# A change to a kernel

A Trainium2 kernel in raw Bass for eight cores. Each change is traced through the code before it is run; then its result is given, and at the end why.

## The inputs

From the reference program:

~~~python
D_MODEL = 1024
BATCH = 8
SEQ = 2048
DEPTH = 4
DEC_BATCH = 128
DEC_SEQ = 4
PAST_LEN = 16384
PAGE_SIZE = 128
EPS = 1e-6
N_A = (DEPTH + 1) // 2
N_B = DEPTH // 2
CHUNK = 128
D_V = 2 * D_MODEL
H_A = 8
HD_A = D_V // H_A
POOL_WINDOWS = (2, 4, 8, 16)
N_POOL_GROUPS = len(POOL_WINDOWS)
GD_B = D_MODEL // N_POOL_GROUPS
POOL_BUF = max(POOL_WINDOWS) - 1
D_FF = 2816
CONV_W = 3
kernel_name = "hybrid_gmlp_pool_convffn_step"
def setup_inputs(seed: int = 0) -> dict:
    key = jax.random.key(seed)
    ks = jax.random.split(key, 20)
    f32 = jnp.float32
    nrm = lambda k, shape, s: jax.random.normal(k, shape, f32) * s
    return {
        "x_prompt": nrm(ks[0], (BATCH, SEQ, D_MODEL), 1.0),
        "x_sample": nrm(ks[1], (DEC_BATCH, DEC_SEQ, D_MODEL), 1.0),
        "state_pool": nrm(ks[2], (N_B, DEC_BATCH, POOL_BUF, D_MODEL), 1.0),
        "state_ffn_conv": nrm(ks[3], (DEPTH, DEC_BATCH, CONV_W - 1, D_FF), 0.5),
        "norm_mix": 1.0 + nrm(ks[4], (DEPTH, D_MODEL), 0.05),
        "norm_ffn": 1.0 + nrm(ks[5], (DEPTH, D_MODEL), 0.05),
        "norm_final": 1.0 + nrm(ks[6], (D_MODEL,), 0.05),
        "w_in_a": nrm(ks[7], (N_A, D_MODEL, 2 * D_V), D_MODEL ** -0.5),
        "g_v_a": 1.0 + nrm(ks[8], (N_A, D_V), 0.05),
        "w_s_a": nrm(ks[9], (N_A, H_A, CHUNK, CHUNK), CHUNK ** -0.5),
        "b_s_a": 1.0 + nrm(ks[10], (N_A, H_A, CHUNK), 0.05),
        "w_out_a": nrm(ks[11], (N_A, D_V, D_MODEL), D_V ** -0.5),
        "w_pool_b": nrm(ks[12], (N_B, N_POOL_GROUPS, GD_B, GD_B), GD_B ** -0.5),
        "scale_b": 1.0 + nrm(ks[13], (N_B, D_MODEL), 0.1),
        "w_gate": nrm(ks[14], (DEPTH, D_MODEL, D_FF), D_MODEL ** -0.5),
        "w_val": nrm(ks[15], (DEPTH, D_MODEL, D_FF), D_MODEL ** -0.5),
        "conv_w": nrm(ks[16], (DEPTH, CONV_W, D_FF), CONV_W ** -0.5),
        "conv_b": nrm(ks[17], (DEPTH, D_FF), 0.01),
        "w_down": nrm(ks[18], (DEPTH, D_FF, D_MODEL), D_FF ** -0.5),
    }
~~~

## The kernel

This version passes the check below. Parts that the changes do not touch are left out, as marked.

~~~python
import numpy as np
from contextlib import ExitStack
import concourse.bass as bass
import concourse.mybir as mybir
from concourse.bass_utils import run_bass_kernel_spmd
F32 = mybir.dt.float32
BF16 = mybir.dt.bfloat16
I32 = mybir.dt.int32
AF = mybir.ActivationFunctionType
ALU = mybir.AluOpType
N_CORES = 8
D = 1024
# ... lines 13 to 15 left out
SEQ = 2048
NSEQ = 16
NG = 2
NP = 1024
NS = 32
NT = NP + NS
TB = [0, 384, 768, 1056]
TW = [384, 384, 288]
KC = 8
FC = 22
# ... lines 26 to 35 left out
def cols(tt):
    return slice(TB[tt], TB[tt + 1])
# ... lines 38 to 45 left out
class Plan:
# ... lines 47 to 49 left out
        self.num = {}
        self.ready = {}
# ... lines 52 to 65 left out
    def up(self, sig, key=None, by=1):
        self.value[sig] = self.value.get(sig, 0) + by
        self.num[sig, key] = self.value[sig]
        return sig, self.value[sig]
    def job(self, name, cost=0.0, **f):
        j = Job(name, f)
        self.jobs.append(j)
        self.clock += cost
        return j
    def at(self, t, fn):
        self.later.append((t, self.nlater, fn))
        self.nlater += 1
        self.later.sort(key=lambda x: (x[0], x[1]))
    def after(self, d, fn):
        self.at(self.clock + d, fn)
# ... lines 81 to 107 left out
        self.stream.append(dict(key=key, name=name, idx=idx, c0=c0, cw=cw, nk=nk, nb=nk * cw * 2))
# ... lines 109 to 120 left out
            u["sem"] = f"d_ring{self.pos % NRS}"
# ... lines 122 to 139 left out
def make_plan():
    p = Plan()
    up, after, at = p.up, p.after, p.at
    stg_free = [None, None, None]
    for g in range(NG):
        for l in range(DEPTH):
            j = l // 2
            if l % 2 == 0:
                for u in range(4):
                    p.unit(("U", g, l, u), "w_in_a", j, u * 512, 512, KC)
                for u in range(4):
                    p.unit(("V", g, l, u), "w_in_a", j, DV + u * 512, 512, KC)
                for q in range(4):
                    p.unit(("O", g, l, q), "w_out_a", j, q * 256, 256, EC)
            else:
                p.unit(("P", g, l), "w_pool_b", j, 0, 256, KC)
            for u in range(6):
                cw = min(512, DFF - u * 512)
                p.unit(("G", g, l, u), "w_gate", l, u * 512, cw, KC)
                p.unit(("A", g, l, u), "w_val", l, u * 512, cw, KC)
            for dc in range(KC):
                p.unit(("D", g, l, dc), "w_down", l, dc * 128, 128, FC)
    def load_x(g, c):
        buf, k = ("xq", c - 3) if g == 0 and 3 <= c < 6 else ("xs", c % 3)
        p.job("load_x", g=g, c=c, buf=buf, k=k)
        up(f"d_{buf}{k}", (g, c), 16)
    def x_in(g, c, alone=False):
        j = p.job("x_in", 1.15, g=g, c=c, alone=alone)
        up("xt", (g, c))
        p.give(j, p.oldest_pair())
        if alone:
            up("xsq", (g, c))
            return j
        up("xTb", (g, c))
# ... lines 174 to 179 stand in the diff
        p.given_back(j.banks, p.ready["xT", j["g"], j["c"]])
    def y_turn(g, c, sid):
        k = c % 3
        free = stg_free[k] if g + 1 < NG else None
        j = p.job("y_turn", 1.0, g=g, c=c, sid=sid, free=free, k0=0)
        up("yt", (g, c))
        p.give(j, p.oldest_pair())
        y_leave(g, c, j)
# ... lines 188 to 196 left out
    def y_last(sid, stats):
# ... lines 198 to 204 left out
        for j in lo:
            p.held.difference_update(j.banks)
            hi = p.job("y_turn", 0.1, g=NG - 1, c=j["c"], sid=sid, free=None, k0=KC - 1)
            hi.banks = j.banks
            up("yt", (NG - 1, j["c"]))
            y_leave(NG - 1, j["c"], hi)
        y_turn(NG - 1, 8, sid)
    def tok_stats(sid, tt, toks, groups, own):
        j = p.job("tok_stats", 0.15 * len(toks), sid=sid, tt=tt, toks=toks, groups=groups, own=own)
        up("tok", (sid, tt))
# ... lines 215 to 217 left out
            up("yrs", (sid, tt))
            return
        p.given_back(j.banks, up("tokin", (sid, tt)))
        up("nws", (sid, tt))
    def norm_steps(sid, to, tt, gidx, dcs, done, of_x=False):
# ... lines 223 to 229 stand in the diff
            up("ssq", (sid, tt))
            box.append(b)
        def s2():
            p.job("rstd", sid=sid, tt=tt, bank=box[0])
            p.held.remove(box[0])
            p.given_back(box, up("ln", (sid, tt)))
            up("rstd", (sid, tt))
        def s3(i):
            p.job("hn", sid=sid, to=to, tt=tt, gidx=gidx, k0=2 * i, of_x=sid[1] if of_x else None)
            up("hn", (to, 2 * i, tt))
            p.ready[to, tt] = up("hn", (to, 2 * i + 1, tt))
# ... lines 241 to 243 left out
    def x_norm(g, to, tt):
        return ("x", g), to, tt, 0, range(KC)
    def x_done(to, tt):
        return lambda: p.tags.add(("h", to, tt))
    def std_norm(sid, to, tt, gidx, d0, dcs, done, of_x=False):
        s1, s2, s3 = norm_steps(sid, to, tt, gidx, dcs, done, of_x)
        after(d0, s1)
        after(d0 + 1.5, s2)
        for i in range(3):
            after(d0 + 3.8 + 1.6 * i, lambda i=i: s3(i))
        after(d0 + 8.6, lambda: s3(3))
    def residual(sid, dc, tt, sq, pl=None):
        up("res", (sid, dc, tt))
        if sq and 2 <= dc < 7:
            up("fold", (sid, dc - 1, tt))
        if sq:
            up("sq", (sid, dc, tt))
        if sq == "last":
            up("yg", (sid, dc, tt))
        if sq == "pool":
            up("xg", (sid, dc, tt))
    def pool_tile(g, l, sid, tt, done):
# ... lines 266 to 269 left out
        def stats():
            toks = [(i, c * 128, span(c)[1]) for i, c in enumerate(chunks)]
            if tt == 2:
                toks.append((3, NP - 15, 47))
            tok_stats(sid, tt, toks, [(128, 0, 3)] if tt < 2 else [(128, 0, 2), (NS, 2, 3), (47, 3, 4)], False)
            if tt == 2:
                p.job("h47", sid=sid, l=l)
                up("h47", sid)
# ... lines 278 to 282 left out
        def hist():
# ... lines 284 to 286 left out
            if tt == 1:
                jb = p.job("hist", 0.4, sid=sid)
                up("hist", sid)
                p.give(jb, [p.oldest()])
                p.given_back(jb.banks, up("pmB", sid))
            if tt == 2:
                after(6.0, rows)
        def rows():
            jb = p.job("rows", 1.7, g=g, j=j, sid=sid, free=stg_free[1])
            up("rows", sid)
# ... lines 297 to 299 left out
        def o(q):
            for ec in (2 * q, 2 * q + 1):
                jb = p.job("po", 0.3, g=g, j=j, l=l, sid=sid, psid=psid, ec=ec, tt=tt)
                up("po", (sid, ec, tt))
                p.give(jb, [p.oldest()])
                p.given_back(jb.banks, up("res", (psid, ec, tt)))
                up("sq", (psid, ec, tt))
            if q == 3 and tt == 2:
                p.release(("P", g, l), ("po", p.num["po", (sid, 7, 2)]))
# ... lines 309 to 311 left out
            if q == 3:
                std_norm(psid, sid + 1, tt, 4 + l, 2.0, range(KC), done)
        after(2.5, stats)
        for i, (c, h) in enumerate([(c, h) for h in range(2) for c in chunks]):
            after(8.0 + 1.0 * i, lambda c=c, h=h: z(c, h))
        after(13.1, hist)
        for q in range(4):
            after(16.0 + 1.8 * q, lambda q=q: o(q))
    def tile_done(g, l, sid, tt, nxt):
        done = lambda: p.tags.add(("h", sid + 1, tt))
        if nxt == "final":
            cs = range(3 * tt, 3 * tt + 3)
            stats = lambda: tok_stats(sid, tt, [(i, c * 128, span(c)[1]) for i, c in enumerate(cs)], [(128, 0, 3)] if tt < 2 else [(128, 0, 2), (NS, 2, 3)], True)
            if g + 1 == NG and tt == 2:
                after(0.0, lambda: y_last(sid, stats))
# ... lines 327 to 339 stand in the diff
                for i in range(4):
                    after(21.5 + 1.4 * i, lambda i=i: s3(i))
            else:
                for c in cs:
                    after(1.3 + 2.0 * (c % 3), lambda c=c: y_turn(g, c, sid))
# ... lines 345 to 351 left out
    def conv_load(g, l):
        p.job("conv_load", g=g, l=l, n=ncv[0])
# ... lines 354 to 361 left out
    def conv_out(g, l, sid):
        free = [(f"d_cout{ci}", p.value.get(f"d_cout{ci}", 0)) for ci in range(3)]
        j = p.job("conv_out", 0.7, g=g, l=l, sid=sid, free=free)
# ... lines 365 to 375 left out
    def pvd_turn():
        j = p.job("pvd_turn", 0.0)
# ... lines 378 to 390 left out
    def one(name, sig, by=1):
# ... lines 392 to 412 left out
    def gmlp(g, l, sid):
# ... lines 414 to 490 left out
        def stat_samp():
            jb = p.job("stat_samp", 0.3, sid=sid)
            up("samp", sid)
# ... lines 494 to 503 left out
        after(2.4, stat_samp)
        after(5.0, lambda: s_part(7))
        after(14.0, s_last)
        after(9.5, v_out)
        after(3.0, lambda: conv_load(g, l))
        after(20.0, conv_turn)
        for half in range(2):
            for tt in range(3):
                for dc in range(4 * half, 4 * half + 4):
# ... lines 513 to 515 left out
                    jb = p.job("o", TW[tt] / 150.0, u=u, sid=sid, dc=dc, tt=tt)
# ... lines 517 to 519 left out
                    p.given_back(jb.banks, ("res", p.num["res", (sid, dc, tt)]))
# ... lines 521 to 525 left out
    def ffn(g, l, sid, nxt):
        if l % 2:
            steps = [(fc, tt) for us in ((0, 1), (2,), (3,), (4,), (5,)) for tt in range(3) for u in us for fc in range(4 * u, min(4 * u + 4, FC))]
        else:
            steps = [(fc, tt) for tts in ((0, 1), (2,)) for u in (0, 1) for tt in tts for fc in range(4 * u, 4 * u + 4)]
            steps += [(fc, tt) for u in range(2, 6) for tt in range(3) for fc in range(4 * u, min(4 * u + 4, FC))]
        vbank = {}
        if nxt == "final":
            def ahead():
# ... lines 535 to 542 stand in the diff
            p.require(("h", sid, tt))
            ug, ua = p.ensure(("G", g, l, fc // 4)), p.ensure(("A", g, l, fc // 4))
            gb = p.oldest()
            p.held.add(gb)
            ab = p.oldest()
            p.held.add(ab)
            vbank[i] = ab
            jb = p.job("gate", (TW[tt] + (2 if tt else 0)) / 300.0, u=ug, g=g, l=l, sid=sid, i=i, fc=fc, tt=tt)
# ... lines 551 to 553 left out
            jv = p.job("val", TW[tt] / 300.0, u=ua, sid=sid, i=i, fc=fc, tt=tt)
            s = up("val", (sid, i))
            p.give(jv, [ab])
            if tt == 2 and (fc % 4 == 3 or fc == FC - 1):
# ... lines 558 to 563 left out
        def prod(i):
# ... lines 565 to 568 left out
            p.num["mTt", (sid, tt)] = p.num["mT", (sid, i)]
# ... lines 570 to 578 left out
        after(4.0, lambda: conv_out(g, l, sid))
        if g == NG - 1:
            after(12.0, lambda: prompt_out(l, sid))
        if nxt == "pool":
            after(6.0, lambda: conv_load(g, l + 1))
            after(30.0, conv_turn)
        if nxt == "final":
            p.job("warm", sid=sid)
            up("warm", sid)
        sq = {"final": "fin" if g + 1 < NG else "last", "std": "std", "pool": "pool"}[nxt]
# ... lines 589 to 591 left out
        for dc, tt in order:
# ... lines 593 to 664 left out
    sid = 0
# ... lines 666 to 674 left out
def build_program():
# ... lines 676 to 680 left out
    x_prompt = din("x_prompt", [SEQ, D])
    x_sample = din("x_sample", [NSEQ * 4, D])
# ... lines 683 to 711 left out
    num, ready = plan.num, plan.ready
    def at(sig, key=None):
        return sig, num[sig, key]
    es = ExitStack()
    with es:
# ... lines 717 to 721 left out
        def alloc(name, shape, dt, off=None):
            nb = int(np.prod(shape[1:])) * (4 if dt in (F32, I32) else 2)
            if off is None:
                off = cursor[0]
                cursor[0] = al(off + nb)
            assert off + nb <= base + ARENA_BYTES, (name, off + nb - base, ARENA_BYTES)
            return nc.alloc_sbuf_tensor_at(name, list(shape), dt, offset=off), off, al(off + nb)
        xT, _, _ = alloc("xT", [128, KC, NT], F32)
        ring, _, _ = alloc("ring", [128, RING // 2], BF16)
        ident, _, _ = alloc("ident", [128, 128], F32)
        maskT, _, _ = alloc("maskT", [128, 128], F32)
        onesb, _, _ = alloc("onesb", [128, 128], BF16)
        epsb, _, _ = alloc("epsb", [128, 1], F32)
        pvd, _, _ = alloc("pvd", [128, KC, 12], F32)
        pvf, _, _ = alloc("pvf", [128, FC, 16], F32)
        msmf, _, _ = alloc("msmf", [128, 8, 32], F32)
        msmp, _, _ = alloc("msmp", [128, 8, 32], BF16)
        brow, _, _ = alloc("brow", [128, 2, 8, 32], BF16)
        browM, _, _ = alloc("browM", [128, 2, 512], BF16)
        band, _, _ = alloc("band", [128, 4, BANDW], BF16)
        zl, _, _ = alloc("zl", [128, 2, D], BF16)
        convhist, _, _ = alloc("convhist", [128, DEPTH, FC, 2], F32)
        rstd, _, _ = alloc("rstd", [128, NT], F32)
        stg, _, _ = alloc("stg", [128, 2, D], F32)
        vstat, _, _ = alloc("vstat", [128, 4, 4], F32)
        nwt, _, _ = alloc("nwt", [128, 2], F32)
        ASb, o_ASb, _ = alloc("ASb", [128, FC, 8, 6], F32)
        ysx, _, _ = alloc("ysx", [128, D], F32, o_ASb)
        cin, _, _ = alloc("cin", [128, 3, 128], F32)
        cout, _, _ = alloc("cout", [128, 3, 128], F32)
        junk, _, _ = alloc("junk", [128, 1024], BF16)
        nws, _, _ = alloc("nws", [128, 3, 4], F32)
        hB, _, e_hB = alloc("hB", [128, KC, NT], BF16, cursor[0])
        UB, _, e_UB = alloc("UB", [128, EC, NT], BF16, e_hB)
        gvb, _, e_gvb = alloc("gvb", [128, DV], F32, e_UB)
        wsf, _, e_wsf = alloc("wsf", [128, 8, 128], F32, e_gvb)
        wsp, _, e_wsp = alloc("wsp", [128, 2, 8 * 128], BF16, e_wsf)
        vsb, _, e_vsb = alloc("vsb", [128, DV], F32, e_wsp)
        vb, _, e_vb = alloc("vb", [128, 2, DV], BF16, e_vsb)
        sel, _, e_sel = alloc("sel", [128, 4, 32], F32, e_vb)
        gvs, _, _ = alloc("gvs", [128, 512], F32, e_sel)
        mT, _, e_mT = alloc("mT", [128, FC, NT], BF16, e_hB)
        cb, _, e_cb = alloc("cb", [128, 4, 384], F32, e_mT)
        cst, _, _ = alloc("cst", [128, FC * 16], F32, e_mT)
        sqb, _, e_sqb = alloc("sqb", [128, 2, KC, 384], BF16, e_cb)
        h47, _, e_h47 = alloc("h47", [128, KC, 47], F32, e_sqb)
# ... lines 768 to 773 stand in the diff
        def sq_of(tt, kc, own):
            if own:
                return hB[:, kc, cols(tt)]
            if tt == 2 and kc < 2:
                return sqx[:, kc, :]
# ... lines 779 to 784 stand in the diff
                return xs[0:n, c % 3, :]
            return ysx[0:n, :] if c % 3 == 2 else stg[0:n, c % 3, :]
        psum = es.enter_context(nc.psum_tensor("psum", [128, 4096], F32))
        def bank(b, c0=0, c1=512):
            return psum[:, b * 512 + c0: b * 512 + c1]
        def pair(b, n=1024):
            return psum[:, b * 512:b * 512 + n]
        sem = {s: es.enter_context(nc.semaphore("s_" + s)) for s in plan.value}
# ... lines 793 to 798 left out
            def wait_ge(self, sig, value):
                if self.seen.get(sig, 0) < value:
                    self.h.wait_ge(sem[sig], value)
                    self.seen[sig] = value
# ... lines 803 to 807 left out
        def tensor_program():
# ... lines 809 to 813 left out
            def x_in(j):
                g, c = j["g"], j["c"]
                n = span(c)[1]
                name, k = xs_slot(g, c)
                pe.wait_ge(*at(f"d_{name}{k}", (g, c)))
                pe.wait_ge(*at("d_ident"))
                bank_free(j)
                pv = pair(j.banks[0]).rearrange("p (k c) -> p k c", c=128)
                for kc in range(KC):
                    i = tr(pv[:, kc, 0:n], xbuf[name][0:n, k, kc * 128:(kc + 1) * 128], ident[0:n, 0:n])
                i.then_inc(sem["xt"], 1)
            def y_turn(j):
                g, c = j["g"], j["c"]
                col0, n = span(c)
                if g + 1 < NG:
                    pe.wait_ge(*at("res", (j["sid"], 7, c // 3)))
                else:
                    pe.wait_ge(*at("yg", (j["sid"], 7, c // 3)))
                bank_free(j)
                pv = pair(j.banks[0])
                for kc in range(j["k0"], KC):
                    i = tr(pv[0:n, kc * 128:(kc + 1) * 128], xT[:, kc, col0:col0 + n], ident[:])
                i.then_inc(sem["yt"], 1)
            def y_lo(j):
                c = j["c"]
                col0, n = span(c)
                pe.wait_ge(*at("yg", (j["sid"], KC - 2, c // 3)))
# ... lines 841 to 844 left out
            def tok_stats(j):
# ... lines 846 to 848 left out
                pe.wait_ge(*at("sq", (sid, 7, tt)))
# ... lines 850 to 854 left out
                ins.then_inc(sem["tok"], 1)
            def ssq(j):
# ... lines 857 to 860 left out
                pe.wait_ge(*j["src"])
# ... lines 862 to 865 left out
            def pvd_turn(j):
# ... lines 867 to 888 left out
            def conv_out(j):
# ... lines 890 to 894 left out
            def prompt_out(j):
                pe.wait_ge("mT", num["mTt", (j["sid"], 2)])
# ... lines 897 to 907 left out
            def u(j):
                tt, ec = j["tt"], j["ec"]
                w = wview(j["u"])
                pe.wait_ge(*ready[j["sid"], tt])
# ... lines 912 to 917 left out
            def v(j):
                c, h = j["c"], j["h"]
                col0, n = span(c)
                pe.wait_ge(*ready[j["sid"], c // 3])
# ... lines 922 to 929 left out
            def v_samp(j):
                pe.wait_ge(*ready[j["sid"], 2])
# ... lines 932 to 937 left out
            def stat_samp(j):
# ... lines 939 to 943 left out
                i.then_inc(sem["samp"], 1)
# ... lines 945 to 979 left out
            def gate(j):
# ... lines 981 to 984 left out
                pe.wait_ge(*ready[j["sid"], tt])
# ... lines 986 to 999 left out
            def d_lo(j):
                dc, tt = j["dc"], j["tt"]
                w = wview(j["u"])
                pe.wait_ge("mT", num["mTt", (j["sid"], tt)])
# ... lines 1004 to 1007 left out
            def d(j):
                dc, tt = j["dc"], j["tt"]
                w = wview(j["u"])
                pe.wait_ge("mT", num["mTt", (j["sid"], tt)])
# ... lines 1012 to 1020 left out
            def z(j):
# ... lines 1022 to 1028 left out
                for q in range(2):
                    for cc in range(2):
                        kc = 4 * h + 2 * q + cc
                        i = mm(bank(j.banks[0], q * 256, (q + 1) * 256)[0:n, :], lhsT=hB[:, kc, col0:col0 + n], rhs=w[:, kc, :], start=(cc == 0), stop=(cc == 1))
                i.then_inc(sem["z"], 1)
            def hist(j):
# ... lines 1035 to 1040 left out
                i.then_inc(sem["hist"], 1)
            def rows(j):
                pe.wait_ge(*at("h47", j["sid"]))
                bank_free(j)
                b = j.banks[0]
                for kc in range(KC):
                    i = tr(psum[0:47, b * 512 + kc * 128:b * 512 + (kc + 1) * 128], h47[:, kc, :], ident[:])
                i.then_inc(sem["rows"], 1)
            def po(j):
                g, jj, ec, tt, sid = j["g"], j["j"], j["ec"], j["tt"], j["sid"]
                wpv = wview(plan.units["P", g, j["l"]])
                gi, c0 = ec // 2, 3 * tt
                mms = []
                if tt > 0:
                    mms.append((0, 16, z_rows(c0 - 1, ec), band[:, gi, 128:144]))
                elif g > 0:
                    pe.wait_ge(*at("zl", jj))
                    mms.append((0, 16, zl[:, jj, ec * 128:(ec + 1) * 128], band[:, gi, 128:144]))
                for c in range(c0, min(c0 + 3, 8)):
                    wd = 144 if (c < c0 + 2 and c < 7) else 128
                    b0 = 144 if (g == 0 and c == 0) else 0
                    mms.append(((c - c0) * 128, wd, z_rows(c, ec), band[:, gi, b0:b0 + wd]))
                    if b0:
                        mms.append((0, 16, z_rows(c, ec), band[:, gi, 288:304]))
                if tt == 2:
                    pe.wait_ge(*at("pmB", sid))
                    mms.append((256, NS, z_rows(8, ec), band[0:NS, gi, 336:336 + NS]))
                    for cc in range(2):
                        mms.append((256, NS, wpv[:, 2 * gi + cc, (ec % 2) * 128:(ec % 2 + 1) * 128], pmB[:, 2 * gi + cc, :]))
                pe.wait_ge(*at("d_band"))
                pe.wait_ge(*at("zc", (sid, c0 + 2, ec // 4)))
# ... lines 1072 to 1074 left out
                i.then_inc(sem["po"], 1)
            work = dict(x_in=x_in, y_turn=y_turn, y_lo=y_lo, tok_stats=tok_stats, ssq=ssq, pvd_turn=pvd_turn, pvf_turn=pvf_turn, conv_turn=conv_turn,
                        conv_out=conv_out, prompt_out=prompt_out, ws_turn=ws_turn, u=u, v=v, v_samp=v_samp, stat_samp=stat_samp, s=s, o=o, gate=gate, val=val,
                        d_lo=d_lo, d=d, z=z, hist=hist, rows=rows, po=po)
            for j in plan.jobs:
                if j.name in work:
                    work[j.name](j)
        def scalar_program():
# ... lines 1083 to 1087 left out
            def ident_load(j):
                nc.scalar.dma_start(out=ident[:], in_=c_ident).then_inc(sem["d_ident"], 16)
            def x_in(j):
                g, c = j["g"], j["c"]
                col0, n = span(c)
                a.wait_ge(*at("xt", (g, c)))
                pv = pair(j.banks[0]).rearrange("p (k c) -> p k c", c=128)
                if j["alone"]:
                    act(out=hB[:, :, col0:col0 + n], in_=pv[:, :, 0:n], func=AF.Square).then_inc(sem["xsq"], 1)
                    return
# ... lines 1098 to 1103 stand in the diff
                pv = pair(j.banks[0]).rearrange("p (k c) -> p k c", c=128)
                act(out=xT[:, :, col0:col0 + n], in_=pv[:, :, 0:n], func=AF.Copy).then_inc(sem["xTa"], 1)
            def warm(j):
                a.wait_ge(*at("ones", 1))
                act(out=nwt[:, 0:1], in_=epsb[:, 0:1], func=AF.Ln).then_inc(sem["warm"], 1)
            def tok_stats(j):
# ... lines 1110 to 1115 left out
                a.wait_ge(*at("tok", (sid, tt)))
# ... lines 1117 to 1123 left out
            def y_turn(j):
                g, c = j["g"], j["c"]
                n = span(c)[1]
                if g + 1 < NG:
                    return
                if c >= 3:
                    a.wait_ge(*at(f"d_y{c % 3}", (g, c - 3)))
                a.wait_ge(*at("yt", (g, c)))
                a.wait_ge(*at("yrs", (j["sid"], c // 3)))
                act(out=y_slot(g, c)[:, 512:D], in_=bank(j.banks[1])[0:n, :], func=AF.Copy, scale=nws[0:n, 2, c % 3:c % 3 + 1]).then_inc(sem["youtb"], 1)
            def rstd_(j):
# ... lines 1135 to 1137 left out
                act(out=rstd[:, cols(tt)], in_=bank(j["bank"], 0, TW[tt]), func=AF.Ln, bias=epsb[:, 0:1], scale=1.0 / D).then_inc(sem["ln"], 1)
                a.wait_ge(*at("ln", (sid, tt)))
                act(out=rstd[:, cols(tt)], in_=rstd[:, cols(tt)], func=AF.Exp, scale=-0.5).then_inc(sem["rstd"], 1)
            def square(sid, dc, tt, out):
                a.wait_ge(*at("res", (sid, dc, tt)))
                act(out=out, in_=xT[:, dc, cols(tt)], func=AF.Square).then_inc(sem["sq"], 1)
            def o(j):
                square(j["sid"], j["dc"], j["tt"], hB[:, j["dc"], cols(j["tt"])])
            def d(j):
                sid, dc, tt, sq = j["sid"], j["dc"], j["tt"], j["sq"]
                if sq in ("std", "fin", "last"):
                    square(sid, dc, tt, hB[:, dc, cols(tt)])
                    if sq == "last":
                        act(out=xT[:, dc, cols(tt)], in_=xT[:, dc, cols(tt)], func=AF.Copy, scale=pvd[:, dc, 8:9]).then_inc(sem["yg"], 1)
                elif sq == "pool":
                    if tt == 2 and dc >= 2:
                        a.wait_ge(*at("tok", (sid, 0)))
                    square(sid, dc, tt, sq_of(tt, dc, False))
                    a.wait_ge(*at("pvd"))
                    act(out=hB[:, dc, cols(tt)], in_=xT[:, dc, cols(tt)], func=AF.Copy, scale=pvd[:, dc, j["l"] + 1:j["l"] + 2]).then_inc(sem["xg"], 1)
            def po(j):
                square(j["psid"], j["ec"], j["tt"], hB[:, j["ec"], cols(j["tt"])])
            def z(j):
                sid, tt, c, h = j["sid"], j["tt"], j["c"], j["h"]
                col0, n = span(c)
                if c == 8:
                    out = mT[0:NS, 18 + 2 * h:20 + 2 * h, 768:1024]
                    inn = bank(j.banks[0])[0:NS, :].rearrange("p (a b) -> p a b", b=256)
# ... lines 1166 to 1171 left out
            def hist(j):
                a.wait_ge(*at("hist", j["sid"]))
                act(out=pmB[:, :, :], in_=bank(j.banks[0], 0, KC * NS).rearrange("p (k c) -> p k c", c=NS), func=AF.Copy).then_inc(sem["pmB"], 1)
            def rows(j):
# ... lines 1176 to 1178 left out
                a.wait_ge(*at("rows", sid))
# ... lines 1180 to 1183 left out
            def conv_turn(j):
# ... lines 1185 to 1187 left out
                act(out=ASb[:, :, :, 0:2], in_=bank(j.banks[0], 0, FC * 16).rearrange("p (f s r) -> p f s r", s=8, r=2), func=AF.Copy).then_inc(sem["as0"], 1)
            def conv_out(j):
# ... lines 1190 to 1194 left out
            def prompt_out(j):
                a.wait_ge(*j["free"])
                a.wait_ge(*at("pro", j["sid"]))
                act(out=cout[0:2 * FC, 0, :], in_=bank(j.banks[0], 0, 128)[0:2 * FC, :], func=AF.Copy).then_inc(sem["proc"], 1)
            def bias_rows(j):
# ... lines 1200 to 1203 left out
                        act(out=browM[32 * n:32 * n + 1, jj, :].rearrange("o (h r i) -> o h r i", r=2, i=128),
                            in_=stg[32 * n:32 * n + 1, 0, jj * 256:(jj + 1) * 256].rearrange("o (h i) -> o h i", i=128).unsqueeze(2).broadcast_to([1, 2, 2, 128]), func=AF.Copy)
                    for n in range(4):
                        i = act(out=brow[32 * n:32 * n + 1, jj, :, :].rearrange("o h (s i) -> o h s i", i=4),
                                in_=stg[32 * n:32 * n + 1, 0, 512 + 32 * jj:544 + 32 * jj].rearrange("o (h i) -> o h i", i=4).unsqueeze(2).broadcast_to([1, 8, 8, 4]), func=AF.Copy)
# ... lines 1209 to 1214 stand in the diff
                sid, c, h = j["sid"], j["c"], j["h"]
                n = span(c)[1]
                hs = slice(h * 1024, (h + 1) * 1024)
                if c > 0:
                    a.wait_ge(*at("vb", (sid, c - 1, h)))
# ... lines 1220 to 1224 left out
                act(out=junk[0:n, :], in_=vsb[0:n, hs], func=AF.Square, scale=DV ** -0.5, accum_out=vstat[0:n, c % 2, h:h + 1]).then_inc(sem["vsq"], 1)
# ... lines 1226 to 1232 left out
            def v_samp(j):
# ... lines 1234 to 1240 left out
                act(out=junk[:, 0:512], in_=vsb[:, 0:512], func=AF.Square, scale=DV ** -0.5, accum_out=vstat[:, 0, 0:1]).then_inc(sem["vsq"], 1)
            def conv(j):
                sid, i, fc, tt, l, g, b = j["sid"], j["i"], j["fc"], j["tt"], j["l"], j["g"], j["bank"]
                nt, cu = TW[tt], i % 4
                npr = nt if tt < 2 else NP - TB[2]
                if ("fold", (sid - 1, 5, 2)) in num:
# ... lines 1247 to 1258 left out
            def prod(j):
                sid, i, tt = j["sid"], j["i"], j["tt"]
                nt, cu = TW[tt], i % 4
                a.wait_ge(*at("conv", (sid, i)))
                act(out=cb[:, cu, 0:nt], in_=cb[:, cu, 0:nt], func=AF.Silu).then_inc(sem["silu"], 1)
            def cst_(j):
                sid = j["sid"]
                a.wait_ge(*at("cb", (sid, 65)))
# ... lines 1267 to 1273 stand in the diff
                if j.name == "z":
                    last_z[0] = num["zc", (j["sid"], j["c"], j["h"])]
                if j.name in work:
                    work[j.name](j)
        def vector_program():
# ... lines 1279 to 1311 left out
            def x_in(j):
                if j["alone"]:
                    return
                g, c = j["g"], j["c"]
                col0, n = span(c)
                v.wait_ge(*at("xt", (g, c)))
                pv = pair(j.banks[0]).rearrange("p (k c) -> p k c", c=128)
# ... lines 1319 to 1324 stand in the diff
                v.wait_ge(*at("yt", (g, c)))
                v.wait_ge(*at("yrs", (j["sid"], c // 3)))
                if j["free"]:
                    v.wait_ge(*j["free"])
                if g + 1 < NG and c % 3 == 2:
                    v.wait_ge(*at("cst", j["sid"]))
                if g + 1 == NG:
                    if c >= 3:
                        v.wait_ge(*at(f"d_y{c % 3}", (g, c - 3)))
                    ts_(out=y_slot(g, c)[:, 0:512], in0=bank(j.banks[0])[0:n, :], scalar1=nws[0:n, 2, c % 3:c % 3 + 1], scalar2=None, op0=ALU.mult).then_inc(sem["yout"], 1)
                    return
                v.wait_ge(*at("d_gfin", g))
                stt(out=y_slot(g, c), in0=pair(j.banks[0])[0:n, :], scalar=nws[0:n, 2, c % 3:c % 3 + 1], in1=gfin[0:n, :], op0=ALU.mult, op1=ALU.mult).then_inc(sem["yout"], 1)
            def tok_stats(j):
# ... lines 1339 to 1344 left out
                v.wait_ge(*at("tok", (sid, tt)))
# ... lines 1346 to 1350 left out
            def hn(j):
                tt, to = j["tt"], j["to"]
                v.wait_ge(*at("pvd"))
                if j["of_x"] is not None:
                    for c in range(3 * tt, 3 * tt + 3):
                        v.wait_ge(*ready["xT", j["of_x"], c])
                v.wait_ge(*at("rstd", (j["sid"], tt)))
                for kc in (j["k0"], j["k0"] + 1):
                    stt(out=hB[:, kc, cols(tt)], in0=xT[:, kc, cols(tt)], scalar=pvd[:, kc, j["gidx"]:j["gidx"] + 1], in1=rstd[:, cols(tt)],
                        op0=ALU.mult, op1=ALU.mult).then_inc(sem["hn"], 1)
            def add(sid, dc, tt, b):
                tt_(out=xT[:, dc, cols(tt)], in0=bank(b, 0, TW[tt]), in1=xT[:, dc, cols(tt)], op=ALU.add).then_inc(sem["res"], 1)
            def fold(sid, dc, tt, where):
                acc = fold_acc(tt)
                mine = sq_of(tt, dc, where)
                v.wait_ge(*at("sq", (sid, dc, tt)))
# ... lines 1367 to 1378 left out
            def d(j):
                sid, dc, tt, sq = j["sid"], j["dc"], j["tt"], j["sq"]
# ... lines 1381 to 1384 left out
            def h47_(j):
                T0 = NP - 15
                v.wait_ge(*at("res", (j["sid"], 7, 2)))
                tt_(out=h47[:, :, :], in0=xT[:, :, T0:NT], in1=pvd[:, :, j["l"]:j["l"] + 1].broadcast_to([128, KC, 47]), op=ALU.mult).then_inc(sem["h47"], 1)
            def po(j):
                ec, tt, jj = j["ec"], j["tt"], j["j"]
                v.wait_ge(*at("po", (j["sid"], ec, tt)))
                stt(out=xT[:, ec, cols(tt)], in0=bank(j.banks[0], 0, TW[tt]), scalar=pvd[:, ec, 9 + jj:10 + jj], in1=xT[:, ec, cols(tt)],
                    op0=ALU.mult, op1=ALU.add).then_inc(sem["res"], 1)
            def pvd_turn(j):
# ... lines 1395 to 1440 left out
            def stat_samp(j):
                sid = j["sid"]
                v.wait_ge(*at("samp", sid))
# ... lines 1444 to 1454 left out
            def s(j):
# ... lines 1456 to 1461 left out
                else:
                    s_in = psum[:, DV:2 * DV].rearrange("p (u x) -> p u x", x=512)[:, :, 0:4 * NS].rearrange("p u (q t) -> p u q t", t=NS)
                    uv = UB[:, :, col0:col0 + n].rearrange("p (u q) t -> p u q t", q=4)
                tt_(out=uv, in0=s_in, in1=uv, op=ALU.mult).then_inc(sem["su"], 1)
            def conv(j):
                sid, i, fc, tt, l, b = j["sid"], j["i"], j["fc"], j["tt"], j["l"], j["bank"]
                nt, cu = TW[tt], i % 4
                npr = nt if tt < 2 else NP - TB[2]
# ... lines 1470 to 1481 left out
                stt(out=cv, in0=ASb[:, fc, :, 0:4], scalar=w[0], in1=cv, op0=ALU.mult, op1=ALU.add)
                cp(out=convhist[:, l, fc, :], in_=bank(b, npr, npr + 2)).then_inc(sem["conv"], 1)
            def prod(j):
                sid, i, fc, tt = j["sid"], j["i"], j["fc"], j["tt"]
                nt, cu = TW[tt], i % 4
# ... lines 1487 to 1493 stand in the diff
                if j.name in work:
                    work[j.name](j)
        def gpsimd_program():
            q = Engine(nc.gpsimd)
            dma = nc.gpsimd.dma_start
# ... lines 1499 to 1501 left out
            def wload(j):
# ... lines 1503 to 1505 left out
                elif u["key"] == ("U", 0, 0, 1):
                    q.wait_ge(*at("rstd", (("x", 0), 0)))
# ... lines 1508 to 1511 left out
                src = weights[u["name"]][u["idx"]].rearrange("(k p) f -> p k f", p=128)[:, :, u["c0"]:u["c0"] + u["cw"]]
                dma(out=wview(u), in_=src).then_inc(sem[u["sem"]], 16)
            def hist_load(j):
                sq0 = j["g"] * 8
                q.wait_ge(*at("d", (j["sid"], 7, 0)))
                dma(out=mT[0:120, 18:22, 0:256], in_=state_pool[j["j"], sq0 * 15:(sq0 + 8) * 15, :].rearrange("r (a b) -> r a b", b=256)).then_inc(sem["d_hist"], 16)
# ... lines 1518 to 1520 left out
            def band_load(j):
                dma(out=band[:], in_=c_band.rearrange("p (a b) -> p a b", b=BANDW)).then_inc(sem["d_band"], 16)
            work = dict(start=start, wload=wload, hist_load=hist_load, setup_pool=setup_pool, band_load=band_load)
            for j in plan.jobs:
                if j.name in work:
                    work[j.name](j)
        def sync_program():
            sp = Engine(nc.sync)
            dma = nc.sync.dma_start
            def x_rows(g, c):
                return x_prompt[g * NP + c * 128:g * NP + (c + 1) * 128, :] if c < 8 else x_sample[g * NS:(g + 1) * NS, :]
            def load_x(j):
                g, c, k = j["g"], j["c"], j["k"]
                if g == 0 and c >= 6:
                    sp.wait_ge(*plan.units["U", 0, 0, 0]["landed"])
                    sp.wait_ge(*at("xt", (0, c - 6)))
                elif g > 0 and c < 3:
                    sp.wait_ge(*at("tok", (4, 2)))
# ... lines 1539 to 1544 stand in the diff
            def y_turn(j):
                g, c = j["g"], j["c"]
                n = span(c)[1]
                dst = y_prompt[g * NP + c * 128:g * NP + c * 128 + 128, :] if c < 8 else y_sample[g * NS:(g + 1) * NS, :]
                sp.wait_ge(*at("yout", (g, c)))
                if g + 1 < NG:
                    dma(out=dst, in_=y_slot(g, c)).then_inc(sem[f"d_ys{c % 3}"], 16)
                else:
                    sp.wait_ge(*at("youtb", (g, c)))
                    dma(out=dst, in_=y_slot(g, c)).then_inc(sem[f"d_y{c % 3}"], 16)
            def rows(j):
                jj, sq0 = j["j"], j["g"] * 8
                sp.wait_ge(*at("rowc", j["sid"]))
                dma(out=pool_sample[jj].rearrange("(s r) d -> s r d", r=15)[sq0:sq0 + 8, 11:15, :], in_=stg[15:47, 1, :]).then_inc(sem["d_rows"], 16)
                if j["g"] == NG - 1:
                    dma(out=pool_prompt[jj, :, :], in_=stg[0:15, 1, :]).then_inc(sem["d_rows"], 16)
            def conv_load(j):
                r0, n = j["g"] * 16, j["n"]
                if n > 0:
                    sp.wait_ge(*at("cvt", n - 1))
                else:
                    sp.wait_ge(*at("pvf_t"))
                for ci, f0, nf in BLOCKS:
                    dma(out=cin[0:nf * 16, ci, :], in_=state_ffn[j["l"], r0:r0 + 16, f0 * 128:(f0 + nf) * 128].rearrange("r (f c) -> f r c", c=128)).then_inc(sem[f"d_cin{ci}"], 16)
            def conv_out(j):
                r0 = j["g"] * 16
                sp.wait_ge(*at("cout", j["sid"]))
                for ci, f0, nf in BLOCKS:
                    dma(out=conv_sample[j["l"], r0:r0 + 16, f0 * 128:(f0 + nf) * 128].rearrange("r (f c) -> f r c", c=128), in_=cout[0:nf * 16, ci, :]).then_inc(sem[f"d_cout{ci}"], 16)
            def prompt_out(j):
                sp.wait_ge(*at("proc", j["sid"]))
                dma(out=conv_prompt[j["l"], :, :].rearrange("r (f c) -> f r c", c=128), in_=cout[0:2 * FC, 0, :]).then_inc(sem["d_cout0"], 16)
            def pvf_load(j):
                for ci, f0, nf in BLOCKS:
                    dma(out=cin[0:12 * nf, ci, :], in_=conv_w[:, f0 * 128:(f0 + nf) * 128].rearrange("r (f c) -> r f c", c=128)).then_inc(sem[f"d_cin{ci}"], 16)
                    dma(out=cin[12 * nf:16 * nf, ci, :], in_=conv_b[:, f0 * 128:(f0 + nf) * 128].rearrange("r (f c) -> r f c", c=128)).then_inc(sem[f"d_cvb{ci}"], 16)
            def carry(j):
                sp.wait_ge(*at("v", (0, 2, 1)))
                for jj in range(2):
                    dma(out=pool_sample[jj].rearrange("(s r) d -> s r d", r=15)[:, 0:11, :],
                        in_=state_pool[jj].rearrange("(s r) d -> s r d", r=15)[:, 4:15, :]).then_inc(sem["d_carry"], 16)
            def bias_load(j):
                for n in range(4):
                    dma(out=stg[32 * n:32 * n + 1, 0, 0:512].rearrange("o (j x) -> o j x", x=256), in_=b_s_a[:, n * 256:(n + 1) * 256].unsqueeze(0)).then_inc(sem[f"d_bias{n}"], 16)
                for n in range(4):
                    dma(out=stg[32 * n:32 * n + 1, 0, 512:576].rearrange("o (j h i) -> o j h i", h=8, i=4),
                        in_=b_s_a.rearrange("j (h i) -> j h i", i=128)[:, :, 0:4].unsqueeze(0)).then_inc(sem[f"d_bias{4 + n}"], 16)
            def mask_load(j):
                dma(out=maskT[:], in_=c_maskT).then_inc(sem["d_mask"], 16)
            def gvb_load(j):
                sid = j["sid"]
                if sid == 6 or sid == 0:
# ... lines 1597 to 1602 stand in the diff
                for u in range(4):
                    dma(out=gvs[32 * u:32 * u + 32, :], in_=g_v_a[j["j"], u * 512:(u + 1) * 512].partition_broadcast(32)).then_inc(sem["d_gvs"], 16)
            def ws_load(j):
                sp.wait_ge(*j["free"])
                dma(out=stg[:, 1, :].rearrange("p (h j) -> p h j", j=128), in_=w_s_a[j["j"]].rearrange("h i j -> i h j")).then_inc(sem["d_ws"], 16)
            def msm_load(j):
                sid = j["sid"]
                sp.wait_ge(*at("msm0"))
                if ("msmp", sid - 3) in num:
                    sp.wait_ge(*at("msmp", sid - 3))
                sp.wait_ge(*at("wsf", (sid, 1)))
                for s in range(8):
                    dma(out=msmf[4 * s:4 * s + 4, :, 4 * s:4 * s + 4], in_=wsf[0:4, :, 0:4]).then_inc(sem["d_msm"], 16)
            def v_out(j):
                sr0 = j["g"] * NS
                sp.wait_ge(*at("vout", j["sid"]))
                for u in range(4):
                    dma(out=gmlp_v[j["j"], sr0:sr0 + NS, u * 512:(u + 1) * 512], in_=stg[32 * u:32 * u + 32, 0, 0:512]).then_inc(sem["d_vout"], 16)
            def gfin_load(j):
# ... lines 1622 to 1628 stand in the diff
                if j.name in work:
                    work[j.name](j)
            for s, total in plan.value.items():
                if s.startswith("d_"):
                    sp.wait_ge(s, total)
# ... lines 1634 to 1661 left out
def make_in_maps(inputs, n_cores=N_CORES):
# ... lines 1663 to 1675 left out
    xp = f(inputs["x_prompt"]); xs = f(inputs["x_sample"])
    sp = f(inputs["state_pool"]); sf = f(inputs["state_ffn_conv"])
# ... lines 1678 to 1701 left out
~~~

## The check

Each version is built for the chip and then run in the instruction-level simulator with its race detector on. The run must end, and the outputs must be finite and agree with the reference within bounds. A version can fail by a data race, a semaphore race, a deadlock, NaN or inf, wrong values, a read of memory that it has not written, or a refusal by the build. The simulator fills memory that was never written with NaN and refuses most reads of bytes that still belong to an earlier tile.

## Change 1, to the kernel above

~~~diff
--- before.py
+++ after.py
@@ -174,6 +174,18 @@
         up("xsqa", (g, c))
         p.ready["xT", g, c] = up("xT", (g, c))
         p.given_back(j.banks, p.ready["xT", g, c], up("xsq", (g, c)))
+    def load_xb(tt):
+        p.job("load_xb", tt=tt)
+        up(f"d_xb{tt}", None, (768, 768, 576)[tt])
+    def x_blk(to, tt):
+        p.job("x_blk", tt=tt)
+        for kc in range(KC):
+            s = up("xblk", (tt, kc))
+        for c in range(3 * tt, 3 * tt + 3):
+            p.ready["xT", 1, c] = s
+        for kc in range(KC):
+            up("xbsq", (tt, kc))
+        p.num["xsq", (1, 3 * tt + 2)] = p.num["xbsq", (tt, KC - 1)]
     def x_copy(j):
         p.job("x_copy", g=j["g"], c=j["c"]).banks = j.banks
         p.ready["xT", j["g"], j["c"]] = up("xTa", (j["g"], j["c"]))
@@ -223,7 +235,7 @@
         box = []
         def s1():
             j = p.job("ssq", 0.16 * len(dcs), sid=sid, tt=tt, dcs=dcs,
-                      src=("xsq", p.num["xsq", (sid[1], 3 * tt + 2)]) if of_x else ("sq", p.num["sq", (sid, 7, tt)]))
+                      src=("xsq" if sid[1] == 0 else "xbsq", p.num["xsq", (sid[1], 3 * tt + 2)]) if of_x else ("sq", p.num["sq", (sid, 7, tt)]))
             b = p.oldest()
             p.held.add(b)
             p.give(j, [b])
@@ -327,13 +339,15 @@
                 return
             after(2.4 if g + 1 < NG else 1.2, stats)
             if g + 1 < NG:
-                def change(c):
-                    y_turn(g, c, sid)
-                    x_in(g + 1, c)
-                    if c < 6:
-                        load_x(g + 1, c + 3)
+                if tt == 0:
+                    load_xb(1)
+                def swap():
+                    x_blk(sid + 1, tt)
+                    if tt == 0:
+                        load_xb(2)
                 for c in cs:
-                    after((3.4 if tt < 2 else 5.0) + 4.6 * (c % 3), lambda c=c: change(c))
+                    after((3.4 if tt < 2 else 5.0) + 2.8 * (c % 3), lambda c=c: y_turn(g, c, sid))
+                after(11.0, swap)
                 s1, s2, s3 = norm_steps(*x_norm(g + 1, sid + 1, tt), x_done(sid + 1, tt), True)
                 after(18.0, s1)
                 after(19.5, s2)
@@ -535,8 +549,7 @@
                 if g + 1 < NG:
                     p.job("gfin_load", g=g, sid=sid)
                     up("d_gfin", g, 16)
-                    for c in range(3):
-                        load_x(g + 1, c)
+                    load_xb(0)
             after(30.0, ahead)
         def gate(i):
             fc, tt = steps[i]
@@ -768,6 +781,8 @@
         pmB, _, e_pmB = alloc("pmB", [128, KC, NS], BF16, e_h47)
         sqx, _, _ = alloc("sqx", [128, 2, 288], BF16, e_pmB)
         xs, _, e_xs = alloc("xs", [128, 3, D], F32, e_cb)
+        xl, _, _ = alloc("xl", [128, KC, 384], F32, e_cb)
+        mTf, _, _ = alloc("mTf", [128, FC, NT // 2], F32, e_hB)
         xq, _, _ = alloc("xq", [128, 3, D], F32, e_UB)
         gfin, _, _ = alloc("gfin", [128, D], F32, e_xs)
         xbuf = {"xs": xs, "xq": xq}
@@ -779,6 +794,10 @@
             return sqb[:, tt % 2, kc, 0:TW[tt]]
         def fold_acc(tt):
             return cb[:, 1 + tt, 0:TW[tt]]
+        def x_land(tt, kc):
+            if tt == 1:
+                return mTf[:, 6 + 2 * kc:8 + 2 * kc, 0:192]
+            return xl[:, kc, 0:TW[tt]]
         def y_slot(g, c):
             n = span(c)[1]
             if g + 1 == NG:
@@ -1098,6 +1117,11 @@
                 act(out=hB[:, 0:4, col0:col0 + n], in_=pv[:, 0:4, 0:n], func=AF.Square).then_inc(sem["xsqa"], 1)
                 a.wait_ge(*at("xTb", (g, c)))
                 act(out=hB[:, 4:8, col0:col0 + n], in_=pv[:, 4:8, 0:n], func=AF.Square).then_inc(sem["xsq"], 1)
+            def x_blk(j):
+                tt = j["tt"]
+                for kc in range(KC):
+                    a.wait_ge(*at("xblk", (tt, kc)))
+                    act(out=hB[:, kc, cols(tt)], in_=xT[:, kc, cols(tt)], func=AF.Square).then_inc(sem["xbsq"], 1)
             def x_copy(j):
                 g, c = j["g"], j["c"]
                 col0, n = span(c)
@@ -1209,6 +1233,8 @@
                 i.then_inc(sem["brow"], 1)
             def u(j):
                 tt, ec = j["tt"], j["ec"]
+                if j["sid"] == 6 and tt == 0 and ec >= 6:
+                    a.wait_ge(*at("xblk", (1, KC - 1)))
                 a.wait_ge(*at("u", (j["sid"], ec, tt)))
                 act(out=UB[:, ec, cols(tt)], in_=bank(j.banks[0], 0, TW[tt]), func=AF.Gelu_apprx_tanh).then_inc(sem["gelu"], 1)
             def v(j):
@@ -1267,7 +1293,7 @@
                 a.wait_ge(*at("mT", (sid, 64)))
                 act(out=cst[:, :].rearrange("p (f s r) -> p f s r", s=8, r=2), in_=ASb[:, :, :, 4:6], func=AF.Copy).then_inc(sem["cst"], 1)
             last_z = [0]
-            work = dict(warm=warm, ident_load=ident_load, x_in=x_in, x_copy=x_copy, tok_stats=tok_stats, y_turn=y_turn, rstd=rstd_, o=o, d=d, po=po, z=z, hist=hist, rows=rows,
+            work = dict(warm=warm, ident_load=ident_load, x_in=x_in, x_blk=x_blk, x_copy=x_copy, tok_stats=tok_stats, y_turn=y_turn, rstd=rstd_, o=o, d=d, po=po, z=z, hist=hist, rows=rows,
                         zl=zl_copy, conv_turn=conv_turn, conv_out=conv_out, prompt_out=prompt_out, bias_rows=bias_rows, u=u, v=v, wsp=wsp_, v_samp=v_samp,
                         conv=conv, prod=prod, cst=cst_)
             for j in plan.jobs:
@@ -1319,6 +1345,15 @@
                 cp(out=xT[:, 4:8, col0:col0 + n], in_=pv[:, 4:8, 0:n]).then_inc(sem["xTb"], 1)
                 v.wait_ge(*at("xsqa", (g, c)))
                 cp(out=xT[:, 0:4, col0:col0 + n], in_=pv[:, 0:4, 0:n]).then_inc(sem["xT"], 1)
+            def x_blk(j):
+                tt = j["tt"]
+                v.wait_ge(*at(f"d_xb{tt}"))
+                v.wait_ge(*at("yt", (0, 3 * tt + 2)))
+                for kc in range(KC):
+                    out = xT[:, kc, cols(tt)]
+                    if tt == 1:
+                        out = out.rearrange("p (h x) -> p h x", x=192)
+                    nc.vector.transpose(out=out, in_=x_land(tt, kc)).then_inc(sem["xblk"], 1)
             def y_turn(j):
                 g, c = j["g"], j["c"]
                 n = span(c)[1]
@@ -1487,7 +1522,7 @@
                 v.wait_ge(*at("val", (sid, i)))
                 v.wait_ge(*at("silu", (sid, i)))
                 tt_(out=mT[:, fc, cols(tt)], in0=cb[:, cu, 0:nt], in1=bank(j["bank"], 0, nt), op=ALU.mult).then_inc(sem["mT"], 1)
-            work = dict(x_in=x_in, y_turn=y_turn, tok_stats=tok_stats, hn=hn, o=o, d=d, h47=h47_, po=po, pvd_turn=pvd_turn,
+            work = dict(x_in=x_in, x_blk=x_blk, y_turn=y_turn, tok_stats=tok_stats, hn=hn, o=o, d=d, h47=h47_, po=po, pvd_turn=pvd_turn,
                         pvf_turn=pvf_turn, ws_turn=ws_turn, sel=sel_, spread=spread, vb=vb_, vstat=vstat_, vb_samp=vb_samp, stat_samp=stat_samp, v_out=v_out,
                         s=s, conv=conv, prod=prod)
             for j in plan.jobs:
@@ -1539,6 +1574,20 @@
                 elif g > 0:
                     sp.wait_ge(*at("xt", (g, c - 3)))
                 dma(out=xbuf[j["buf"]][0:span(c)[1], k, :], in_=x_rows(g, c)).then_inc(sem[f"d_{j['buf']}{k}"], 16)
+            def load_xb(j):
+                tt = j["tt"]
+                sp.wait_ge(*(at("tok", (4, 2)), at("d", (5, 7, 0)), at("xblk", (0, KC - 1)))[tt])
+                t0, n = NP + TB[tt], min(384, NP - TB[tt])
+                src = x_prompt[t0:t0 + n, :].rearrange("(t i) (k q j) -> t q i k j", i=32, q=4, j=32)
+                samp = x_sample[NS:2 * NS, :].rearrange("i (k q j) -> q i k j", q=4, j=32)
+                for t in range(TW[tt] // 32):
+                    for q in range(4):
+                        qs = slice(32 * q, 32 * q + 32)
+                        if tt == 1:
+                            out = mTf[qs, 6 + t // 6:22:2, (t % 6) * 32:(t % 6 + 1) * 32]
+                        else:
+                            out = xl[qs, :, t * 32:(t + 1) * 32]
+                        dma(out=out, in_=src[t, q] if t * 32 < n else samp[q]).then_inc(sem[f"d_xb{tt}"], 16)
             def vec_load(j):
                 for i, (src, a, b) in enumerate(((norm_mix, 0, 4), (norm_ffn, 4, 8), (norm_final, 8, 9), (scale_b, 9, 11))):
                     dma(out=stg[a:b, 1, :], in_=src).then_inc(sem[f"d_vec{i}"], 16)
@@ -1597,6 +1646,8 @@
                     sp.wait_ge(*at("xt", (0, 5)))
                 if sid > 0:
                     sp.wait_ge(*at("d", (sid - 1, 7, 2)))
+                if sid == 6:
+                    sp.wait_ge(*at("xblk", (1, KC - 1)))
                 dma(out=gvb[:], in_=g_v_a[j["j"]].partition_broadcast(128)).then_inc(sem["d_gvb"], 16)
             def gvs_load(j):
                 sp.wait_ge(*at("v", (j["sid"], 1, 1)))
@@ -1622,7 +1673,7 @@
                 sp.wait_ge(*at("rows", j["sid"] - 1))
                 sp.wait_ge(*at("po", (j["sid"] - 1, 7, 2)))
                 dma(out=gfin[:], in_=norm_final[0].partition_broadcast(128)).then_inc(sem["d_gfin"], 16)
-            work = dict(load_x=load_x, vec_load=vec_load, y_turn=y_turn, rows=rows, conv_load=conv_load, conv_out=conv_out,
+            work = dict(load_x=load_x, load_xb=load_xb, vec_load=vec_load, y_turn=y_turn, rows=rows, conv_load=conv_load, conv_out=conv_out,
                         prompt_out=prompt_out, pvf_load=pvf_load, carry=carry, bias_load=bias_load, mask_load=mask_load, gvb_load=gvb_load, gvs_load=gvs_load, ws_load=ws_load,
                         msm_load=msm_load, v_out=v_out, gfin_load=gfin_load)
             for j in plan.jobs:
~~~

### Trace

1. Hunks in order.
- Plan: `load_xb` (semaphores d_xb0, d_xb1 and d_xb2, counts 768, 768, 576) and `x_blk` (semaphores xblk and xbsq, 8 per tile).
- `norm_steps`: the ssq source becomes xbsq for the second group.
- `tile_done`: per-chunk y_turn, then one `swap` at 11.0; `x_in` and `load_x` for group 1 go.
- `ahead`: `load_xb(0)` replaces three loads.
- Allocation: `xl` at e_cb, `mTf` at e_hB; `x_land` picks between them.
- Scalar: squares into hB; `u` gains a wait for sid 6, tile 0, ec >= 6.
- Vector: 8 transposes per tile from the landing buffer into xT.
- Sync: `load_xb` issues the small DMAs; `gvb_load` waits on xblk for sid 6.
- Three work tables gain the names.

2. Semaphore totals. Tile 0: `TW[tt] // 32` = 12 by 4 quadrants = 48 DMAs, times 16 = 768. Tile 1 is the same. Tile 2: 9 * 4 * 16 = 576. These equal `(768, 768, 576)`. Vector waits `at(f"d_xb{tt}")`, the full total on a semaphore used once, so no partial completion can satisfy it. That fits the Trainium skill's DMA page, where only the full count means landed.

3. Data layout. `src[t, q]` is [i=32, k=8, j=32], and the destination `xl[qs, :, t*32:(t+1)*32]` is [32, 8, 32]. Partition 32q+i, row k, column 32t+j then holds token 32t+i, feature 128k+32q+j. A 32x32 blockwise transpose puts feature 128k+32q+j on partition 32q+j, at column 32t+i. That is xT's layout. The Vector page says that engine transposes independent 32x32 blocks, SBUF to SBUF, which is what is needed here.

4. Tile 1 indices. For t=0 the rows are `6:22:2`, namely 6, 8, ..., 20, eight of them, columns 0:32. For t=5 the columns are 160:192. For t=6 the rows are 7, 9, ..., 21. `x_land(1, kc)` reads rows 6+2kc and 7+2kc, columns 0:192, so stream position 192h + x is token 192h + x. The output is split `(h x)` with x=192, the same shape [128, 2, 192]. 192 is six whole blocks, so no block straddles a row. The skill does not say whether a transpose operand may have two free dims; nothing printed forbids it.

5. Tile 2. n = min(384, 1024-768) = 256, so t=0..7 take the prompt and t=8 gives `256 < 256` false, taking `samp[q]` of rows 32:64 of x_sample. The landing width is 288. `src[8, q]` is never evaluated. The sample columns land at 256:288, where chunk 8 belongs.

6. Landing bytes of xl. 8*384*4 = 12288 bytes from e_cb; sqb is 2*8*384*2 = 12288 and xs is 3*1024*4 = 12288, so all three cover the same range and gfin, at e_xs, is untouched. Does anything still use sqb at the first load? `at("tok", (4, 2))` follows the statistics matmuls that consume those squares; some of that code is left out. The load for tile 2 waits `xblk (0, 7)`, after the last read of tile 0 by Vector. That reuse closes.

7. Landing bytes of mTf. A row of 528 fp32 is 2112 bytes, the same as a row of mT, and columns 0:192 are bf16 columns 0:384, tile 0 only. The readers of those are the down-projection matmuls of tile 0. `at("d", (5, 7, 0))` is the last output chunk of tile 0 and matmuls complete in program order, so all are done provided chunk 7 comes last among tile 0; `order` is left out, and `tile_done` for the tile is what calls the load.

8. What of the next layer aliases rows 6 to 21? From e_hB, UB takes 33792 bytes (rows 0 to 15), gvb the next 8192 (to 41984), wsf the next 4096 (to 46080).
- UB rows 6 to 15, tile 0: Scalar `u` waits `xblk (1, KC - 1)`. Tiles 1 and 2 use other columns.
- gvb: `gvb_load` has the same wait.
- wsf: landing row 20 is 42240 to 43008 and row 21 is 44352 to 45120, both inside wsf, and no wait was added.

9. Is wsf a fault? The masked matrix is prepared in `ws_turn`, which stands in the PE and Vector tables. If Vector writes it, Vector has already waited for d_xb1 and issued the tile-1 transposes, as long as `x_blk` for tile 1 precedes `ws_turn` in the plan. The former is placed 11.0 after tile 1 ends; tile 2 still needs its last chunks of 22 matmuls of 288 columns before the gmlp layer's jobs, so the former likely comes first. Wsf also aliases mT columns of tiles 1 and 2, so its write must come after tile 2's matmuls anyway. Vector's hn of tile 1 waits `ready["xT", 1, c]`, the last xblk value of that tile, so if it too precedes `ws_turn` in the plan, the read is complete before the later write. The body of `ws_turn` is left out; no failure shows.

10. vsb and vb also overlap xl: with wsp ending at 50176, vsb spans 50176 to 58368 and xl 52608 to 64896. Formerly PE read xs; now Vector reads xl for tile 2. Scalar's `v` writes vsb after PE's `v`. If PE's `u` for tile 2 precedes `v`, PE has waited `ready[6, 2]`, an hn that Vector runs after `x_blk(2)`. The units list all four U before the V units, which agrees with that order; the job loop itself is left out.

11. Overwriting xT. Vector waits `at("yt", (0, 3 * tt + 2))`, so the three PE transposes have read the tile. The Scalar squares of sid 5 also read it, but Vector's own y_turn jobs waited on yrs, which follows tok, which waits sq of chunk 7. Times: the last y_turn is at 3.4+5.6 = 9.0, or 10.6 for tile 2, before 11.0. Ordered.

12. hB and the norm. Scalar waits `xblk (tt, kc)` for each square, after the old squares were consumed by tok. ssq waits xbsq at the value stored in `p.num["xsq", (1, 3*tt+2)]`, set at 11.0 before s1 at 18.0. hn waits `ready["xT", 1, c]`, a pair returned by `up` holding the last xblk value, which covers the same-engine read after write.

13. Deadlock. Sync order: gfin, load 0, load 1 (waits PE), y stores, load 2 (waits Vector's x_blk 0, needing load 0 and yt). Nothing earlier on Vector needs load 2. Scalar's new wait in `u` likely sits after tile 1's norm work in the plan. No cycle.

14. Removed waits. Group 1 used xt only in `load_x`, no longer called for it; `gvb_load` still uses (0, 5), which exists. The PSUM pairs of the removed `x_in` are no longer taken.

15. The forecast is a pass. The riskiest access is the tile-1 landing in mT's tile-0 columns while the next layer's buffers share those bytes; `a.wait_ge(*at("xblk", (1, KC - 1)))` and its twin in `gvb_load` close it, with wsf closed by hn's wait on the last xblk value of tile 1. What remains is unseen plan order around wsf and vsb, a race if wrong, and the two-dim transpose operand.

Verdict before the run: it passes the check (chance of passing: 77 in 100).

### Result

The version passed the check. It also gave the right result on a Trainium2 chip.

## Why change 1 passed

A near version failed with a semaphore race:

~~~text
SemaphoreRace: DVE (I-30569) waits for semaphore $214 s_d_xb >= 768, which can be met by SP (I-34739) (incremented it to 16), SP (I-34740) (incremented it to 32), SP (I-34741) (incremented it to 48), SP (I-34742) (incremented it to 64), SP (I-34743) (incremented it to 80), SP (I-34744) (incremented it to 96), SP (I-34745) (incremented it to 112), SP (I-34746) (incremented it to 128), SP (I-34747) (incremented it to 144), SP (I-34748) (incremented it to 160), SP (I-34749) (incremented it to 176), SP (I-34750) (incremented it to 192), SP (I-34751) (incremented it to 208), SP (I-34752) (incremented it to 224), SP (I-34753) (incremented it to 240), SP (I-34754) (incremented it to 256), SP (I-347 [cut]
~~~

From that version to this one:

~~~diff
--- before.py
+++ after.py
@@ -177,5 +177,5 @@
     def load_xb(tt):
         p.job("load_xb", tt=tt)
-        up("d_xb", tt, (768, 768, 576)[tt])
+        up(f"d_xb{tt}", None, (768, 768, 576)[tt])
     def x_blk(to, tt):
         p.job("x_blk", tt=tt)
@@ -1348,5 +1348,5 @@
             def x_blk(j):
                 tt = j["tt"]
-                v.wait_ge(*at("d_xb", tt))
+                v.wait_ge(*at(f"d_xb{tt}"))
                 v.wait_ge(*at("yt", (0, 3 * tt + 2)))
                 for kc in range(KC):
@@ -1588,5 +1588,5 @@
                         else:
                             out = xl[qs, :, t * 32:(t + 1) * 32]
-                        dma(out=out, in_=src[t, q] if t * 32 < n else samp[q]).then_inc(sem["d_xb"], 16)
+                        dma(out=out, in_=src[t, q] if t * 32 < n else samp[q]).then_inc(sem[f"d_xb{tt}"], 16)
             def vec_load(j):
                 for i, (src, a, b) in enumerate(((norm_mix, 0, 4), (norm_ffn, 4, 8), (norm_final, 8, 9), (scale_b, 9, 11))):
@@ -1647,4 +1647,6 @@
                 if sid > 0:
                     sp.wait_ge(*at("d", (sid - 1, 7, 2)))
+                if sid == 6:
+                    sp.wait_ge(*at("xblk", (1, KC - 1)))
                 dma(out=gvb[:], in_=g_v_a[j["j"]].partition_broadcast(128)).then_inc(sem["d_gvb"], 16)
             def gvs_load(j):
~~~

The likeliest break is two successive scattered loads in flight together. `load_xb(1)` is planned when tile 0's output chunks end, and Sync holds it only on `at("d", (5, 7, 0))`, a count of PE's work. Nothing makes it wait for Vector's `x_blk` of tile 0, so its 48 DMAs can be in flight beside load 0's 48. Load 2 waits for `at("xblk", (0, KC - 1))`, not for load 1, so it can overlap load 1 in the same way.

The near version put all of them on one `d_xb`. Vector's first wait, `s_d_xb >= 768`, could then be filled partly by load 1's increments while pieces of tile 0 were still landing. The message names DVE (I-30569) and SP increments from I-34739 on. It is cut before any increment past 256, so that load 1's are among those listed is likely, not shown.

Here `up(f"d_xb{tt}", None, (768, 768, 576)[tt])`, the matching `v.wait_ge(*at(f"d_xb{tt}"))` and `sem[f"d_xb{tt}"]` give each load its own semaphore. Its wait asks for every increment: 48 * 16 = 768 for tiles 0 and 1, and 36 * 16 = 576 for tile 2. The rule comes from the Trainium skill's page on DMA bandwidth and descriptors: DMAs in flight that share a semaphore can satisfy a wait before the earlier one has landed. The message is a semaphore race on that shared semaphore, and the version that gives each load its own, still with 36 or 48 DMAs on each, passed. The diff also adds the `xblk` wait in `gvb_load`, which keeps gvb's DMA off the tile-1 landing rows and does not order load 1's `d_xb` increments after Vector's first wait or after load 0's increments.

The trace in hindsight. The forecast was right. Step 2 decided it: a full total on a semaphore used once. It did not add that loads 0 and 1, and loads 1 and 2, can overlap, which is why separate semaphores are needed.

Step 14 is false: "Group 1 used xt only in `load_x`". Scalar's and Vector's `x_in` also waited `at("xt", (g, c))`; this is harmless, since group 1 no longer calls `x_in`.

The recounted byte offsets of steps 6 to 10 hold. Steps 6, 7, 9 and 10 rested partly on left-out code: the tok body, `order`, `ws_turn` and the gmlp job loop. The simulator's pass settles their ordering doubts for the detector. The chip's right result supports the transpose with two free dims, an open doubt of steps 4 and 15.

To carry over. When one load is split into many DMAs, that load is waited for alone, and the next load's increments are ordered neither after the wait for the first load nor after the first load's increments, check that each load has its own semaphore and that the wait asks for that load's full count.
